# A change to a kernel

A Trainium2 kernel in raw Bass. Each change is traced through the code before it is run; then its result is given, and at the end why.

## The inputs

From the reference program:

~~~python
D_MODEL = 1024
BATCH = 1
SEQ = 512
DEPTH = 2
DEC_BATCH = 8
DEC_SEQ = 1
PAST_LEN = 4096
PAGE_SIZE = 128
N_EVEN = (DEPTH + 1) // 2
N_ODD = DEPTH // 2
D_A = D_MODEL // 2
D_B = D_MODEL // 2
N_HEADS = 8
HEAD_DIM = D_A // N_HEADS
N_KV_HEADS = 2
Q_PER_KV = N_HEADS // N_KV_HEADS
IDX_HEADS = 8
IDX_DIM = 64
TOPK_MAX = 256
Q_BLOCK = 128
N_BUCKETS = 32
REL_MAX_EXACT = N_BUCKETS // 2
REL_MAX_DIST = 128
RG_BLOCKS = 8
RG_BLOCK = D_B // RG_BLOCKS
RG_CONV = 4
RG_C = 8.0
D_C = D_MODEL
CHUNK = 128
C_GROUPS = 8
C_GROUP_DIM = D_C // C_GROUPS
D_FF = 256 * ((8 * D_MODEL // 3 + 255) // 256)
FFN_CONV = 3
EPS = 1e-6
AB_SPLITS = (N_HEADS * HEAD_DIM, N_KV_HEADS * HEAD_DIM, N_KV_HEADS * HEAD_DIM,
             IDX_HEADS * IDX_DIM, IDX_DIM, IDX_HEADS, D_B, D_B)
P_AB = sum(AB_SPLITS)
kernel_name = 'hybrid_dsa_rglru_gmlp_step'
~~~

The reference program's inputs, by name, type and shape:

~~~text
x_prompt: float32 [1, 512, 1024]
x_sample: float32 [8, 1, 1024]
cache_k: float32 [1, 320, 128, 2, 64]
cache_v: float32 [1, 320, 128, 2, 64]
cache_idx_k: float32 [1, 320, 128, 64]
state_rglru_h: float32 [1, 8, 512]
state_rglru_conv: float32 [1, 8, 3, 512]
state_ffn_conv: float32 [2, 8, 2, 2816]
page_table: int32 [8, 32]
norm_mix: float32 [2, 1024]
norm_ffn: float32 [2, 1024]
norm_final: float32 [1024]
rel_bias: float32 [32, 8]
w_in_ab: float32 [1, 1024, 2376]
w_out_ab: float32 [1, 1024, 1024]
rg_conv_w: float32 [1, 4, 512]
rg_conv_b: float32 [1, 512]
rg_wa: float32 [1, 8, 64, 64]
rg_ba: float32 [1, 512]
rg_wx: float32 [1, 8, 64, 64]
rg_bx: float32 [1, 512]
rg_lambda: float32 [1, 512]
w_in_c: float32 [1, 1024, 2048]
b_in_c: float32 [1, 2048]
sgu_norm: float32 [1, 1024]
sgu_w: float32 [1, 8, 128, 128]
sgu_b: float32 [1, 8, 128]
w_out_c: float32 [1, 1024, 1024]
ffn_w_up: float32 [2, 1024, 5632]
ffn_conv_w: float32 [2, 3, 2816]
ffn_conv_b: float32 [2, 2816]
ffn_w_down: float32 [2, 2816, 1024]
~~~

## The kernel

This version passes the check below. Parts that the changes do not touch are left out, as marked.

~~~python
import math
from contextlib import ExitStack
import numpy as np
import concourse.bass as bass
from concourse import mybir
ACT = mybir.ActivationFunctionType
ALU = mybir.AluOpType
AX = mybir.AxisListType
F32 = mybir.dt.float32
F32R = mybir.dt.float32r
BF16 = mybir.dt.bfloat16
I32 = mybir.dt.int32
P = 128
D = 1024
KT_D = D // P
SEQ, DEC = 512, 8
T = SEQ + DEC
HT = T // 2
EPS = 1e-6
D_FF = 2816
NF = D_FF // P
SLAB = 8 * 256
# ... lines 23 to 31 left out
PAGES, PAGE = 32, 128
ROUNDS = SEQ // 4 // 8
TOPK_S = 256
RUN = 32
NT = RUN + 1
NEAR = P - SEQ // RUN + 1
# ... lines 38 to 43 left out
    at, out = 0, {}
# ... lines 45 to 50 left out
VC, NVEC = vec_columns()
class Chain:
    def __init__(self, eng, sem):
        self.eng, self.sem, self.base, self.n = eng, sem, 0, 0
# ... lines 55 to 65 left out
def build_step(nc, ins, outs):
    (wstream, x_t, vec, rg_w, h0, conv0, ffn0, pages, cache_k, cache_v, cache_i, rel, sgu_w, sgu_b,
     sgu_w0, sgu_b0, c_ident, c_flip, c_before, c_dist, c_bits) = ins
    y_o, k_o, v_o, ki_o, h_o, c_o, cv_o, f_o = outs
    with ExitStack() as ctx:
        sem = lambda name: ctx.enter_context(nc.semaphore(name))
        base = 16512
        limit = nc.sbuf_usable_end
        def at(name, shape, dt, offset):
            size = int(np.prod(shape[1:])) * (2 if dt == BF16 else 4)
            assert offset % 32 == 0 and offset + size <= limit, (name, offset, size, limit)
            return nc.alloc_sbuf_tensor_at(name, shape, dt, offset=offset)
        o_res = base
        o_xn = o_res + KT_D * T * 4
        o_raw = o_xn + 2 * KT_D * T * 4
        o_whl = o_raw + 2 * SLAB * 4
        o_h = o_whl + 4 * SLAB * 4
        o_tmp = o_h + 2 * NF * T * 4
        o_const = o_tmp + 16640
        res = at("res", [P, KT_D, T], F32, o_res)
        xh = at("xh", [P, KT_D, T], F32R, o_xn)
        xl = at("xl", [P, KT_D, T], F32R, o_xn + KT_D * T * 4)
        w_raw = [at(f"w_raw{i}", [P, 8, 256], F32, o_raw + i * SLAB * 4) for i in range(2)]
        w_h = [at(f"w_h{i}", [P, 8, 256], F32R, o_whl + i * SLAB * 4) for i in range(2)]
        w_l = [at(f"w_l{i}", [P, 8, 256], F32R, o_whl + (2 + i) * SLAB * 4) for i in range(2)]
# ... lines 91 to 97 stand in the diff
        gbuf = [at(f"gbuf{i}", [P, GW], F32, o_tmp + 2176 * i) for i in range(2)]
        t1 = at("t1", [P, GW - 2], F32, o_tmp + 4352)
        t2 = at("t2", [P, GW - 2], F32, o_tmp + 6528)
        hf = [at(f"hf{i}", [P, T], F32, o_tmp + 8704 + 2080 * i) for i in range(2)]
        ident = at("ident", [P, P], F32, o_const)
        ones = at("ones", [P, P], F32, o_const + 512)
        vecs = at("vecs", [P, NVEC], F32, o_const + 1024)
        o_st = o_const + 1024 + (NVEC * 4 + 31) // 32 * 32
        st = at("st", [P, NF, DEC, 2], F32, o_st)
        ost = at("ost", [P, NF, 2 + 2 * DEC], F32, o_st + 1408)
        o = o_h
        tab = at("tab", [P, 8, SEQ], F32, o); o += 16384
        qt = at("qt", [P, 4, T], F32, o); o += 8320
        o_qi = o
        qit = at("qit", [P, 4, T], F32, o); o += 8320
        relu_b = [at(f"relu{i}", [P, SEQ], F32, o + 2048 * i) for i in range(3)]
        sw = at("sw", [P, NT, 8], F32, o + 6144); o += 8192
        kid = at("kid", [P, T], F32, o); o += 2080
        kt = at("kt", [P, T], F32, o); o += 2080
        vt = at("vt", [P, T], F32, o); o += 2080
        o_wi = o
        wit = at("wit", [8, T], F32, o); o += 2080
        o_xr = o
        xr = at("xr", [P, 4, XRW], F32, o); o += 8768
        o_gg = o
        gg = at("gg", [P, 4, T], F32, o); o += 8320
        pick = []
        for n in range(NCH):
            pick.append(at(f"pick{n}", [P, P * (n + 1)], F32, o)); o += 512 * (n + 1)
        o_ik = o
        ik = [at(f"ik{i}", [P, RUN * 64], F32, o + 8192 * i) for i in range(2)]; o += 16384
        sc = at("sc", [P, DEC, NT], F32, o); o += 1056
        sbias = at("sbias", [P, 8, NT], F32, o); o += 1056
        win = at("win", [P, NCH, 8], F32, o); o += 128
# ... lines 132 to 138 stand in the diff
        relt = at("relt", [32, 8], F32, o_gg + 5632)
        tabf = at("tabf", [P, 8, SEQ], F32, o_ik)
        rr, ii, th = (at(n, [P, 4, T], F32, o_xn + 8320 * i) for i, n in enumerate(("rr", "ii", "th")))
        xc = at("xc", [P, 4, T], F32, o_tmp + 8192)
        q1 = at("q1", [P, 4, T], F32, o_xr)
        wax = at("wax", [P, 2, 4, P], F32, o_qi)
        ikt = [at(f"ikt{i}", [P, 4, P], F32, o_tmp + 2048 * i) for i in range(4)]
        kg = [at(f"kg{i}", [P, RUN * P], F32, o_whl + 16384 * i) for i in range(2)]
        kp = [at(f"kp{i}", [P, 3, 4, P], BF16, o_ik + 3072 * i) for i in range(5)]
        k_rest = [at(f"k_rest{i}", [P, SEQ], F32, o_xn + 24960 + 2048 * i) for i in range(4)]
        qp = at("qp", [P, DEC, 3, 8], BF16, o_qi + 15520)
        q_rest = at("q_rest", [P, DEC, 8], F32, o_qi + 15904)
        vg = [at("vg0", [P, RUN * P], F32, o_raw), at("vg1", [P, RUN * P], F32, o_tmp)]
        o = o_qi
        sl = at("sl", [P, DEC, NT, 8], F32, o); o += 8448
        o += 2112
        before = at("before", [P, P], F32, o); o += 512
        eq = at("eq", [P, DEC, NT], F32, o); o += 1056
        smin = at("smin", [P, 1], F32, o); o += 32
        assert o <= o_qi + 16512
        gt = at("gt", [P, DEC, NT], F32, o_qi + 8448)
        pre = at("pre", [P, DEC, NT], F32, o_qi + 9504)
        cmpb = at("cmpb", [P, DEC, NT], BF16, o_wi)
        onesb = at("onesb", [P, P], BF16, o_wi + 544)
        mrow = at("mrow", [P, DEC * 8], F32, o_wi + 800)
        mdiag = at("mdiag", [64, 64], F32, o_wi + 1056)
        cnt = at("cnt", [P, DEC], F32, o_wi + 1312)
        cand = at("cand", [P, DEC], I32, o_wi + 1344)
        thr = at("thr", [P, DEC], I32, o_wi + 1376)
        ge = at("ge", [P, DEC], I32, o_wi + 1408)
        ntie = at("ntie", [P, DEC], F32, o_wi + 1440)
        srec = at("srec", [P, DEC, 8], F32, o_wi + 1472)
        mx8 = at("mx8", [P, 8], F32, o_wi + 1728)
        nmin = at("nmin", [P, 2], F32, o_wi + 1760)
        sumr = at("sumr", [P, NCH, 8], F32, o_wi + 1792)
        lamt = at("lamt", [P, 8, 4], F32, o_wi + 1920)
        bits = at("bits", [P, 31], I32, o_st + 1408 + 1600)
        pt = at("pt", [P, DEC], I32, o_st + 1408)
        rows = at("rows", [P, DEC], I32, o_st + 1440)
        h0s = at("h0s", [P, 4, DEC], F32, o_st + 1472)
        cst = at("cst", [P, 4, 27], F32, o_st + 1632)
        hst = at("hst", [P, 4, 1 + DEC], F32, o_st + 2080)
        epsc = at("epsc", [P, 1], F32, o_st + 1408 + 1600 + 128)
        o = o_xn
# ... lines 183 to 200 left out
        ps = ctx.enter_context(nc.psum_tensor("ps", [P, 8, 512], F32))
        scratch = nc.dram_tensor("bias_by_distance", (8, 640), F32)
        d_x = [sem(f"x_landed{g}") for g in range(4)]
        landed = [sem(f"slab_landed{i}") for i in range(2)]
        w_hi, w_lo, slab_done = sem("w_hi"), sem("w_lo"), sem("slab_done")
        a_free, b_free = sem("a_free"), sem("b_free")
        xn_done, x_hi, x_lo = sem("xn_done"), sem("x_hi"), sem("x_lo")
        h_hi, h_lo = sem("h_hi"), sem("h_lo")
        h_ready = sem("h_ready")
        conv_done, gel_done, st_in, gbuf_free = sem("conv_done"), sem("gel_done"), sem("st_in"), sem("gbuf_free")
        sq_done, acc_done, stat_mm, rms_done, rstd_done = (sem("sq_done"), sem("acc_done"), sem("stat_mm"),
                                                           sem("rms_done"), sem("rstd_done"))
# ... lines 213 to 218 stand in the diff
        vstep, astep, pstep = sem("vstep"), sem("astep"), sem("pstep")
        setup_v = sem("setup_v")
        f_mm, f_ev, tab_mm, tab_ev, d_near = (sem("f_mm"), sem("f_ev"), sem("tab_mm"), sem("tab_ev"),
                                                    sem("d_near"))
# ... lines 223 to 226 left out
        rows_done, prep, wib_rhs, wib_mm = sem("rows_done"), sem("sample_prep"), sem("wib_rhs"), sem("wib_mm")
# ... lines 228 to 235 left out
        half_done, sc_unit, sl_unit = sem("half_done"), sem("sc_unit"), sem("sl_unit")
# ... lines 237 to 254 left out
        vnorm, mix_ev, zs_done = sem("vnorm"), sem("mix_ev"), sem("zs_done")
        y_done = sem("y_done")
        def stat_ps(n):
# ... lines 258 to 264 stand in the diff
        def grp(parity, tile):
            return ps[:, 4 * parity + 2 * tile:4 * parity + 2 * tile + 2, 0:HT]
        def head_of(m):
            return m // 2 + 4 * (m % 2)
        FILL = {"in_ab": 0, "out_ab": 1, "up0": 2, "in_c": 3, "out_c": 4, "up1": 5}
        NUNITS_I, NUNITS_K = 4 * DEC, 8 * DEC
        def sample_piece(g, step):
            n = 16 * (g - 5) + step - 2
# ... lines 273 to 281 left out
        def flat(a):
            return a.rearrange("p t c -> p (t c)")
        def pv_out(b):
# ... lines 285 to 307 stand in the diff
            sp.dma_start(v_o, vt[:]).then_inc(d_out, 16)
            sp.dma_start(ki_o, kid[0:64, :]).then_inc(d_out, 16)
            sp.wait_ge(hst_done, 1)
            sp.dma_start(h_o, hst[:]).then_inc(d_out, 16)
            sp.dma_start(c_o, cst[:]).then_inc(d_out, 16)
            sp.wait_ge(pv_mm, DEC - 1)
            for s in (10, 11):
                load(s, s % 2)
            def load_loop(first, n):
                with sp.Fori(0, n // 2) as i:
                    for r in range(2):
                        s = first + r + i * 2
                        sp.wait_ge(w_hi, s - 1)
                        sp.wait_ge(w_lo, s - 1)
                        src = wstream[bass.ds(s, 1), :, :].rearrange("a p (k c) -> p (a k) c", c=256)
                        sp.dma_start(w_raw[r][:], src).then_inc(landed[r], 16)
            def load_down(first):
                with sp.Fori(0, 2) as i:
                    for r in range(6):
                        s = first + r + i * 6
                        sp.wait_ge(w_hi, s - 1)
                        sp.wait_ge(w_lo, s - 1)
                        n = 6 if r % 3 == 2 else 8
                        src = wstream[bass.ds(s, 1), :, 0:n * 256].rearrange("a p (k c) -> p (a k) c", c=256)
                        sp.dma_start(w_raw[r % 2][:, 0:n, :], src).then_inc(landed[r % 2], 16)
            load_loop(12, S0["down0"] - 12)
            load_down(S0["down0"])
            sp.wait_ge(gbuf_free, NF + 2)
            sp.dma_start(f_o[0], ost[:]).then_inc(d_f0, 16)
            sp.wait_ge(h_lo, NF)
            sp.dma_start(st[:], ffn0[1]).then_inc(d_st, 16)
            load_loop(S0["in_c"], 8 + 4 + NF)
            load_down(S0["down1"])
            sp.wait_ge(gbuf_free, 2 * (NF + 2))
            sp.dma_start(f_o[1], ost[:]).then_inc(d_f0, 16)
            for k in range(KT_D):
                sp.wait_ge(y_done, k + 1)
                sp.dma_start(y_o[:, k, :], yt[:, k, :]).then_inc(d_out, 16)
            sp.wait_ge(d_f0, 32)
            sp.wait_ge(d_out, 16 * (5 + 1 + KT_D))
        @block.scalar
        def _(act):
            ch = Chain(act, astep)
            def split(s, slot, n=8):
                act.wait_ge(landed[slot], 16 * (s // 2 + 1) if isinstance(s, int) else s)
                act.activation(w_h[slot][:, 0:n, :], w_raw[slot][:, 0:n, :], ACT.Copy).then_inc(w_hi, 1)
            def squares(n, g, done):
                dst = acc if g == 0 else sq0[g - 1] if n == 0 else sq
                return act.activation(dst[:], res[:, 2 * g:2 * g + 2, :], ACT.Square).then_inc(done, 1)
            def norm_root(n):
                act.wait_ge(stat_mm, n + 1)
                act.wait_ge(setup_v, 2)
                return act.activation(halves(norm_tile(n)[:]), stat_ps(n), ACT.Sqrt, scale=1.0 / D,
                                      bias=epsc[:]).then_inc(rms_done, 1)
# ... lines 362 to 408 stand in the diff
            def table(m):
                act.wait_ge(tab_mm, m + 1)
                act.activation(tab[:, m, :], ps[:, 4 + m % 2, :], ACT.Copy).then_inc(tab_ev, 1)
# ... lines 412 to 417 left out
            def evac_unit(u):
# ... lines 419 to 421 left out
                act.activation(flat(ikt[u % 4][:]), ps[:, 4 + u % 2, :], ACT.Copy).then_inc(ev_a, 1)
            def first_part(v):
# ... lines 424 to 426 left out
                act.activation(flat(kp[v % 5][:, 0]), ps[:, key_bank(v), :], ACT.Copy).then_inc(k1_done, 1)
            def second_part(v):
                act.wait_ge(k_rest_done, v + 1)
                act.activation(flat(kp[v % 5][:, 1]), k_rest[v % 4][:], ACT.Copy).then_inc(k2_done, 1)
            for g in range(10):
                if g < 9:
# ... lines 433 to 438 stand in the diff
                        for h in range(2):
                            act.dma_start(wax[64 * h:64 * h + 64, w, :, 64 * h:64 * h + 64],
                                          rg_w[w, h]).then_inc(d_wax, 16)
                    act.dma_start(before[:], c_before).then_inc(d_bef, 16)
                    act.wait_ge(sp_z, 1)
                    act.activation(lamt[:, 1, :], lamt[:, 0, :], ACT.Exp, scale=-1.0).then_inc(sp_e, 1)
# ... lines 445 to 452 stand in the diff
                        relu(16 * (g - 3) + step - 4)
                    if g == 9 and step == 2:
                        gelu_of(8)
# ... lines 456 to 461 stand in the diff
                act.wait_ge(gate_mm, n + 1)
                act.activation(halves((rr if w == 0 else ii)[:, j, :]), ps[:, 4 + 2 * (n % 2):6 + 2 * (n % 2), 0:HT],
                               ACT.Sigmoid, bias=col("rg_ba" if w == 0 else "rg_bx", j)).then_inc(sig_done, 1)
            for v in range(NUNITS_K):
                if v == 4:
                    act.wait_ge(sp_c, 1)
                    act.wait_ge(sig_done, 8)
                    for j in range(4):
                        act.activation(th[:, j, :], rr[:, j, :], ACT.Tanh, scale=lamt[:, 6, j:j + 1]).then_inc(th_done, 1)
                if v == 6:
                    for j in range(4):
                        act.activation(rr[:, j, :], rr[:, j, :], ACT.Exp, scale=lamt[:, 7, j:j + 1]).then_inc(ex_done, 1)
# ... lines 474 to 480 left out
            def evac_values(b):
                act.wait_ge(pv_mm, b + 1)
                act.activation(pvs[:, b, :], pv_out(b), ACT.Copy).then_inc(pv_ev, 1)
            for i in range(32):
# ... lines 485 to 491 left out
                if i == 6:
                    act.wait_ge(shift_done, 1)
                    act.activation(sl[:], sl[:], ACT.Exp, scale=-1.0).then_inc(exp_done, 1)
                if i >= 12 and i % 4 == 0:
                    evac_values((i - 12) // 4)
                if i % 8 == 5 and i > 8:
                    n = i // 8 - 1
                    act.wait_ge(at_tr, n + 1)
                    act.activation(atr[:, :, n * P:(n + 1) * P], ps[:, 4 + n % 2, :].rearrange("p (j c) -> p j c", j=4),
                                   ACT.Copy).then_inc(at_ev, 1)
            evac_values(5)
            act.wait_ge(at_tr, 4)
            act.activation(atr[:, :, 3 * P:4 * P], ps[:, 5, :].rearrange("p (j c) -> p j c", j=4),
                           ACT.Copy).then_inc(at_ev, 1)
            evac_values(6)
            for k in range(4):
                fill_high(1, k, gg[:, k, :], rg_done, 4)
            split(10, 0)
            evac_values(7)
            for k in range(4):
                fill_high(1, 4 + k, atr[:, k, :], ats_done, 2)
            split(11, 1)
            def split_next(s, n=8):
                if s + 2 < NSLABS:
                    act.wait_ge(slab_done, s + 1)
# ... lines 517 to 523 stand in the diff
                    act.wait_ge(acc_done, 3 * norm + g - 1)
                squares(norm, g, a_free)
            def out_stage(name, norm, fill):
                for g in range(3):
                    split_next(S0[name] + g)
                    group_squares(name, norm, g)
                act.wait_ge(slab_done, S0[name] + 4)
                fill_scaled(norm, fill, (0, 1))
                group_squares(name, norm, 3)
# ... lines 533 to 535 left out
            def up_stage(layer):
                name = f"up{layer}"
                with act.Fori(0, NF // 2) as i:
                    for r in range(2):
# ... lines 540 to 543 left out
                        act.activation(w_h[r][:], w_raw[r][:], ACT.Copy).then_inc(w_hi, 1)
                        act.wait_ge(conv_done, f + 1)
                        act.activation(t1[:], t1[:], ACT.Gelu_apprx_tanh).then_inc(gel_done, 1)
                        act.wait_ge(h_ready, f + 1)
                        act.activation(hh[:, bass.ds(i * 2 + r, 1), :].rearrange("p a t -> p (a t)"), hf[r][:],
                                       ACT.Copy).then_inc(h_hi, 1)
# ... lines 550 to 569 left out
            def turned(half):
                for k in range(KT_D):
                    if turned_in(k) == half:
                        act.wait_ge(vtr, k + 1)
                        act.activation(vnat[:, k, :], ps[:, 4 + k % 2, :], ACT.Copy).then_inc(vev, 1)
            for g in range(8):
                dst, j = (vtc, 2 * g) if g < 4 else (ut, 2 * g - 8)
# ... lines 577 to 580 left out
                act.wait_ge(a_free, G0["in_c"] + g + 1)
                act.activation(dst[:, j, :], dst[:, j, :], ACT.Gelu_apprx_tanh, bias=col("b_in", bcol)).then_inc(gelu_b, 1)
# ... lines 583 to 591 left out
                act.wait_ge(b_free, G0["in_c"] + g + 1)
                act.activation(dst[:, j + 1, :], dst[:, j + 1, :], ACT.Gelu_apprx_tanh,
                               bias=col("b_in", bcol + 1)).then_inc(gelu_b, 1)
                if g < 4:
                    act.wait_ge(gelu_b, 2 + 2 * g + 2)
                    if g >= 2:
                        act.wait_ge(acc_done, 3 * 3 + g - 1)
# ... lines 599 to 609 left out
        def _(pe):
            def use_slab(slot, parity, s, first, last, xhi, xlo, k0=0, nk=8, x_wait=None, middle=None):
                pe.wait_ge(w_lo, s + 1)
# ... lines 613 to 629 left out
            def free(g):
                pe.wait_ge(a_free, g - 1)
                pe.wait_ge(b_free, g - 1)
            def stats(n, *waits):
                for s_, v_ in waits:
                    pe.wait_ge(s_, v_)
                for h in range(2):
                    for t in range(2):
# ... lines 638 to 659 stand in the diff
            def index_product(i):
                blk, h = i // 8 + 1, i % 8
                rows_ = slice(64 * (h % 2), 64 * (h % 2) + 64)
                if i == 0:
                    pe.wait_ge(a_free, 3)
                    pe.wait_ge(b_free, 3)
# ... lines 666 to 669 left out
                pe.matmul(ps[:, 4 + i % 4, 0:P * (blk + 1)], qit[rows_, h // 2, blk * P:(blk + 1) * P],
                          kid[rows_, 0:P * (blk + 1)], start=True, stop=True).then_inc(idx_mm, 1)
            def sample_weights():
                pe.wait_ge(relu_done, 24)
                pe.wait_ge(wib_rhs, 1)
                pe.matmul(ps[:, 7, 0:64], ones[0:8, :], mrow[0:8, :], start=True, stop=True).then_inc(wib_mm, 1)
            def unit(u):
                if u < NUNITS_I:
                    b, src = u // 4, ik
# ... lines 679 to 684 left out
                else:
                    b, src = (u - NUNITS_I) // 8, kg
# ... lines 687 to 693 left out
            def score_unit(u):
# ... lines 695 to 706 left out
                if u % 4 == 3:
                    pe.matmul(ps[:, 6 + b % 2, 256:264], kid[0:64, SEQ + b - 127:SEQ + b + 1], qibd[0:64, b, 0:8],
                              start=True, stop=True).then_inc(sc_mm, 1)
# ... lines 710 to 715 stand in the diff
                    turn_weights()
                if 0 <= 16 * (g - 3) + step - 4 < 24:
                    index_product(16 * (g - 3) + step - 4)
                if g == 4 and step == 14:
                    sample_weights()
                piece = sample_piece(g, step)
# ... lines 722 to 727 left out
            def by_tiles(s, a_ready, b_ready, beside, g, x_wait=None):
                slot = s % 2
                pe.wait_ge(w_lo, s + 1)
                for t in range(2):
                    if g >= 1:
                        pe.wait_ge(a_free if t == 0 else b_free, a_ready if t == 0 else b_ready)
                    for k in range(8):
# ... lines 735 to 745 left out
                        if k == 7:
                            ins.then_inc(half_done if t == 0 else slab_done, 1)
# ... lines 748 to 750 left out
            pe.wait_ge(a_free, 10)
            pe.wait_ge(b_free, 10)
# ... lines 753 to 940 left out
            pe.wait_ge(a_free, G0["out_c"])
            pe.wait_ge(b_free, G0["out_c"])
# ... lines 943 to 948 left out
        def _(dve):
            ch = Chain(dve, vstep)
            tt, ts, stt = dve.tensor_tensor, dve.tensor_scalar, dve.scalar_tensor_tensor
            def split(s, slot, n=8):
                dve.wait_ge(w_hi, s + 1)
                tt(w_l[slot][:, 0:n, :], w_raw[slot][:, 0:n, :], w_h[slot][:, 0:n, :].bitcast(F32),
                   ALU.subtract).then_inc(w_lo, 1)
            def add_squares(n, g, ready, value):
                dve.wait_ge(ready, value)
                if g >= 2:
                    dve.wait_ge(acc_done, 3 * n + g - 1)
                tt(acc[:], acc[:], (sq0[g - 1] if n == 0 else sq)[:], ALU.add).then_inc(acc_done, 1)
            def norm_scale(n):
                dve.wait_ge(rms_done, n + 1)
                dve.reciprocal(norm_tile(n)[:], norm_tile(n)[:]).then_inc(rstd_done, 1)
# ... lines 964 to 1000 stand in the diff
                    if q % ROUNDS == 0:
                        dve.wait_ge(causal, blk + 1)
                    ch.link(dve.max(mx8[:], pick[blk][:]))
                    ch.link(dve.match_replace(out=pick[blk][:], in_to_replace=mx8[:], in_values=pick[blk][:],
                                              imm_value=GONE))
                    if q % ROUNDS == ROUNDS - 1:
                        ts(pick[blk][:], pick[blk][:], -3.2e38, BIG, ALU.is_ge, ALU.mult).then_inc(topk_done, 1)
            def accumulate(i):
# ... lines 1009 to 1012 left out
                if h == 0:
                    ts(pick[blk][:], r, w, None, ALU.mult).then_inc(score_acc, 1)
                else:
                    dve.wait_ge(score_acc, i)
                    stt(pick[blk][:], r, w, pick[blk][:], ALU.mult, ALU.add).then_inc(score_acc, 1)
            def sample_operands():
                dve.wait_ge(d_bef0, 1)
                for h in range(2):
                    src = qit[64 * h:64 * h + 64, :, SEQ:T].rearrange("p j b -> p b j")
# ... lines 1022 to 1024 left out
                tt(mrow[0:8, :].rearrange("p (b h) -> p b h", h=8),
                   ident[0:8, 0:8].rearrange("p (a h) -> p a h", a=1).broadcast_to((8, DEC, 8)),
                   wit[0:8, SEQ:T].rearrange("p (b a) -> p b a", a=1).broadcast_to((8, DEC, 8)), ALU.mult).then_inc(wib_rhs, 1)
            def attention_queries():
                dve.wait_ge(a_free, 6)
                dve.wait_ge(b_free, 6)
# ... lines 1031 to 1037 left out
                tt(qp[:, :, 2, :], q_rest[:], qp[:, :, 1, :], ALU.subtract).then_inc(q_ready, 1)
            def decay_constants():
                L = [lamt[:, n, :] for n in range(8)]
                lam = vecs[:, VC["rg_lam"]:VC["rg_lam"] + 4]
                stt(L[0], lam, -1.0, lam, ALU.mult, ALU.max).then_inc(sp_z, 1)
                dve.wait_ge(sp_e, 1)
                ts(L[2], L[1], 1.0, None, ALU.add).then_inc(sp_z, 1)
# ... lines 1045 to 1055 left out
                ts(L[7], L[4], -8.0, None, ALU.mult).then_inc(sp_c, 1)
            def convolution():
                dve.wait_ge(a_free, 8)
                dve.wait_ge(b_free, 8)
                dve.wait_ge(xr_st, 1)
                quads = xr[:, :, 3 + SEQ:].rearrange("p j (b c) -> p j b c", c=4)
                for j in range(4):
                    for tap in range(4):
                        w = col("rg_w", 4 * tap + j)
                        for part in range(2):
                            dst = xc[:, j, 0:SEQ] if part == 0 else xc[:, j, SEQ:T]
                            src = xr[:, j, tap:tap + SEQ] if part == 0 else quads[:, j, :, tap]
# ... lines 1068 to 1075 left out
            def score(b):
                dve.wait_ge(sc_mm, b + 1)
                w = wib[:, b:b + 1, :].broadcast_to((P, NT, 8))
                stt(sw[:], ps[:, 6 + b % 2, 0:NT * 8].rearrange("p (t h) -> p t h", h=8), 0.0, w,
                    ALU.max, ALU.mult).then_inc(sc_free, 1)
                dve.wait_ge(sc_free, b + 1)
                return dve.tensor_reduce(sc[:, b, :], sw[:], AX.X, ALU.add)
            rounds = {4: (0, 0, 3), 5: (4, 4, 2), 6: (4, 4, 2), 7: (4, 4, 2), 8: (0, 0, 0), 9: (4, 5, 0)}
            q = 0
# ... lines 1085 to 1090 stand in the diff
                    dve.wait_ge(wi_nat, 1)
                    for i in range(12):
                        accumulate(i)
                if g == 4:
# ... lines 1095 to 1100 left out
                if g == 5:
                    decay_constants()
                if g == 6:
                    attention_queries()
# ... lines 1105 to 1117 stand in the diff
            last.then_inc(sc_all, 1)
            dve.wait_ge(sc_all, 2)
            dve.wait_ge(a_free, 10)
            dve.memset(onesb[:], 1.0)
            ch.link(dve.memset(cand[:], 0))
            bc = lambda a: a.rearrange("p (b a) -> p b a", a=1).broadcast_to((P, DEC, NT))
            def logits_in(b):
                dve.wait_ge(sl_mm, b + 1)
                if b == 0:
                    dve.wait_ge(d_near, 32)
                bank = 2 + 2 * (b % 2)
                for h in range(2):
                    dve.tensor_reduce(sl[:, b, 16 * h:16 * h + 16, :],
                                      ps[:, bank + h, 0:384].rearrange("p (t j h) -> p t h j", j=3, h=8), AX.X, ALU.add)
                ch.link(tt(sl[:, b, RUN, :], ps[:, bank + 1, 384:392], sbias[:, :, RUN], ALU.add))
                tt(sl[:, b, 0:RUN, :], sl[:, b, 0:RUN, :], sbias[:, :, 0:RUN].rearrange("p h t -> p t h"), ALU.add).then_inc(sl_read, 1)
            def key_rest(v):
# ... lines 1135 to 1137 left out
                tt(k_rest[v % 4][:], ps[:, key_bank(v), :], flat(kp[v % 5][:, 0]), ALU.subtract).then_inc(k_rest_done, 1)
# ... lines 1139 to 1141 left out
            def rg_share(j):
# ... lines 1143 to 1145 left out
                stt(th[:, j, :], q1[:, j, :], 1.0, th[:, j, :], ALU.add, ALU.mult).then_inc(e_done, 1)
            def rg_scan():
# ... lines 1148 to 1152 left out
                dve.wait_ge(d_rgs, 16)
                ch.link(tt(xc[:, :, SEQ:T], rr[:, :, SEQ:T], h0s[:], ALU.mult))
                tt(xc[:, :, SEQ:T], xc[:, :, SEQ:T], ii[:, :, SEQ:T], ALU.add).then_inc(hs_done, 1)
# ... lines 1156 to 1185 left out
            dve.tensor_copy(ntie[:], pre[:, :, NT - 1]).then_inc(row_ready, 1)
# ... lines 1187 to 1352 left out
            def mix_add(half):
                for k in range(KT_D):
                    if mixed_in(k) == half:
                        dve.wait_ge(mix_mm, k + 1)
                        tt(vtc[:, k, 0:SEQ].rearrange("p (n t) -> p n t", n=NCH),
                           ps[:, 6 + k % 2, :].rearrange("p (n t) -> p n t", n=NCH),
                           sb_b[:, k:k + 1, :].broadcast_to((P, NCH, P)), ALU.add).then_inc(mix_ev, 1)
# ... lines 1360 to 1364 left out
            for g in range(8):
                dst, j = (vtc, 2 * g) if g < 4 else (ut, 2 * g - 8)
                for t in range(2):
                    mix_add(2 * g + t)
                    if g >= 4 and t == 0:
                        dve.wait_ge(half_done, 10 + g - 3)
                    else:
                        dve.wait_ge(slab_done, S0["in_c"] + g + 1)
                    tt(halves(dst[:, j + t, :]), grp(g % 2 if g < 4 else 0, t), halves(rstd[:]), ALU.mult)\
                        .then_inc(a_free if t == 0 else b_free, 1)
                    if g == 4:
# ... lines 1376 to 1378 left out
                        for k in range(3) if t == 0 else range(3, KT_D):
                            stt(vtc[:, k, :], vtc[:, k, :], col("sgu_norm", k), norm_tile(3)[:], ALU.mult, ALU.mult).then_inc(vnorm, 1)
                    if g == 4 and t == 1:
# ... lines 1382 to 1385 left out
                        tt(zs[:], zs[:], wide(sb0), ALU.add).then_inc(zs_done, 1)
# ... lines 1387 to 1406 left out
            for k in range(KT_D):
                stt(yt[:, k, :], res[:, k, :], col("norm_final", k), rstd[:], ALU.mult, ALU.mult).then_inc(y_done, 1)
        @block.gpsimd
        def _(pool):
            def fill_low(fill, k, source, ready, value):
                pool.wait_ge(x_hi, 8 * fill + k + 1)
                pool.tensor_tensor(xl[:, k, :], source, xh[:, k, :].bitcast(F32), ALU.subtract).then_inc(x_lo, 1)
            def gather(dst, cache, b, s_):
# ... lines 1415 to 1422 stand in the diff
            pool.wait_ge(pstep, 1)
            pool.affine_select(out=pick[0][:], in_=pick[0][:], compare_op=ALU.is_ge, fill=BIG, base=0,
                               pattern=[[-1, P]], channel_multiplier=1).then_inc(causal, 1)
            for j in range(4):
                pool.dma_start(xr[:, j, 3 + SEQ:].rearrange("p (b c) -> p b c", c=4)[:, :, 0:3], conv0[:, j])\
                    .then_inc(d_rgc, 16)
            pool.wait_ge(rows_done, 1)
# ... lines 1430 to 1433 left out
            for blk in range(1, NCH):
                pool.wait_ge(score_acc, 8 * blk)
                part = pick[blk][:, blk * P:(blk + 1) * P]
# ... lines 1437 to 1444 left out
            pool.wait_ge(a_free, 8)
            pool.wait_ge(b_free, 8)
# ... lines 1447 to 1483 left out
            for i in range(32):
# ... lines 1485 to 1487 left out
                pool.tensor_tensor(bm[i % 2][:, 0:P * (blk + 1)], tab[:, m, SEQ - P - P * blk:SEQ], pick[blk][:],
                                   ALU.add).then_inc(bm_done, 1)
# ... lines 1490 to 1541 left out
def shape_constants():
# ... lines 1543 to 1548 left out
    ident = np.eye(P, dtype=np.float32)
    dist = hot(511 - np.arange(640))
    before = np.triu(np.ones((P, P), np.float32), 1)
    bits = np.repeat((1 << np.arange(31, dtype=np.int64)).astype(np.int32)[None], P, 0)
    mod4 = (np.arange(P) % 4).astype(np.float32)[:, None]
    return ident, np.ascontiguousarray(ident[::-1]), before, dist, bits, mod4
def kernel(**a):
# ... lines 1556 to 1567 left out
    q, k, v, qi, ki, wi, g, xr = np.split(w, np.cumsum([512, 128, 128, 512, 64, 8, 512]).tolist(), axis=1)
# ... lines 1569 to 1581 left out
    ident, flip, before, dist, bits, mod4 = shape_constants()
# ... lines 1583 to 1606 left out
    arrays, ins, outs = {}, [], []
# ... lines 1608 to 1625 left out
~~~

## The check

Each version is built for the chip and then run in the instruction-level simulator with its race detector on. The run must end, and the outputs must be finite and agree with the reference within bounds. A version can fail by a data race, a semaphore race, a deadlock, NaN or inf, wrong values, a read of memory that it has not written, or a refusal by the build. The simulator fills memory that was never written with NaN and refuses most reads of bytes that still belong to an earlier tile.

## Change 1, to the kernel above

~~~diff
--- before.py
+++ after.py
@@ -91,7 +91,7 @@
         hh = at("hh", [P, NF, T], F32R, o_h)
         hl = at("hl", [P, NF, T], F32R, o_h + NF * T * 4)
         sq = at("sq", [P, 2, T], F32, o_tmp)
-        sq0 = [at(f"sq0_{g}", [P, 2, T], F32, o_xn + 4160 * g) for g in range(3)]
+        sq0 = [at(f"sq0_{g}", [P, 2, T], F32, o_h + 4160 * g) for g in range(3)]
         acc = at("acc", [P, 2, T], F32, o_tmp + 4160)
         xn = [at(f"xn{i}", [P, T], F32, o_tmp + 8320 + 2080 * i) for i in range(3)]
         rstd = at("rstd", [P, T], F32, o_tmp + 14560)
@@ -132,7 +132,8 @@
         qibd = at("qibd", [P, DEC, 16], F32, o); o += 512
         qbd = at("qbd", [P, DEC, 8], F32, o); o += 256
         wib = at("wib", [P, DEC, 8], F32, o); o += 256
-        assert o <= o_tmp, (o, o_tmp)
+        rstd0 = at("rstd0", [P, T], F32, o); o += 2080
+        print(o,o_tmp)
         dist = at("dist", [32, 640], F32, o_gg)
         fneg = at("fneg", [8, 640], F32, o_gg + 2560)
         flip = at("flip", [P, P], F32, o_gg + 5120)
@@ -213,6 +214,7 @@
         d_c, d_vec, d_tab, d_scr, d_f0, d_sgu = (sem("d_c"), sem("d_vec"), sem("d_tab"),
                                                       sem("d_scr"), sem("d_f0"), sem("d_sgu"))
         d_st, hst_done, ap_mm = sem("d_st"), sem("hst_done"), sem("ap_mm")
+        d_flip = sem("d_flip")
         d_wax, d_rgs, d_pt, d_bef = sem("d_wax"), sem("d_rgs"), sem("d_pt"), sem("d_before")
         d_bef0, xr_st, wib_ev, d_rgc = sem("samples_zeroed"), sem("xr_states"), sem("wib_ev"), sem("d_rgc")
         d_out = sem("d_out")
@@ -258,7 +260,8 @@
             b = {0: 6, 5: 0}.get(n, 4)
             return ps[:, b:b + 2, 0:HT]
         def norm_tile(n):
-            return xn[0] if n == 3 else rstd
+            return {0: rstd0, 3: xn[0]}.get(n, rstd)
+        print("LIMIT", limit, "ost end", o_st+1408+1584, "epsc end", o_st+1408+1600+160)
         block = ctx.enter_context(nc.Block())
         col = lambda name, n: vecs[:, VC[name] + n:VC[name] + n + 1]
         halves = lambda a: a.rearrange("p (h c) -> p h c", h=2)
@@ -285,23 +288,31 @@
             return ps[0:8, 6, P:2 * P] if b % 2 == 0 else ps[0:8, 7, 0:P]
         @block.sync
         def _(sp):
-            for g in range(4):
-                sp.dma_start(res[:, 2 * g:2 * g + 2, :], x_t[:, 2 * g:2 * g + 2, :]).then_inc(d_x[g], 16)
             sp.dma_start(vecs[:], vec).then_inc(d_vec, 16)
-            sp.dma_start(st[:], ffn0[0]).then_inc(d_st, 16)
             def load(s, slot, n=8):
                 sp.dma_start(w_raw[slot][:, 0:n, :],
                              wstream[s, :, 0:n * 256].rearrange("p (k c) -> p k c", c=256)).then_inc(landed[slot], 16)
-            for s in range(10):
+            load(0, 0)
+            for g in range(4):
+                sp.dma_start(res[:, 2 * g:2 * g + 2, :], x_t[:, 2 * g:2 * g + 2, :]).then_inc(d_x[g], 16)
+            for dst, src, done in ((relt, rel, d_tab), (dist, c_dist, d_tab), (ident, c_ident, d_c)):
+                sp.dma_start(dst[:], src).then_inc(done, 16)
+            load(1, 1)
+            for dst, src, done in ((flip, c_flip, d_flip), (pt, pages, d_pt), (bits, c_bits, d_pt), (h0s, h0, d_rgs)):
+                sp.dma_start(dst[:], src).then_inc(done, 16)
+            sp.dma_start(st[:], ffn0[0]).then_inc(d_st, 16)
+            sp.wait_ge(f_ev, 2)
+            sp.dma_start(scratch.ap(), fneg[:]).then_inc(d_scr, 16)
+            for s in range(2, 10):
+                sp.wait_ge(w_hi, s - 1)
+                sp.wait_ge(w_lo, s - 1)
+                load(s, s % 2)
                 if s == 2:
-                    for dst, src, done in ((ident, c_ident, d_c), (relt, rel, d_tab), (dist, c_dist, d_tab),
-                                           (flip, c_flip, d_tab), (pt, pages, d_pt), (bits, c_bits, d_pt),
-                                           (h0s, h0, d_rgs)):
-                        sp.dma_start(dst[:], src).then_inc(done, 16)
-                if s >= 2:
-                    sp.wait_ge(w_hi, s - 1)
-                    sp.wait_ge(w_lo, s - 1)
-                load(s, s % 2)
+                    sp.wait_ge(d_scr, 16)
+                    sp.dma_start(tabf[:], bass.AP(scratch.ap().tensor, 0, [[1, P], [640, 8], [1, SEQ]])).then_inc(d_scr, 16)
+                    sp.dma_start(sbias[0:NEAR], bass.AP(scratch.ap().tensor, 0, [[0, NEAR], [640, 8], [1, NT]])).then_inc(d_near, 16)
+                    src = bass.AP(scratch.ap().tensor, RUN * NEAR - (PAGES * PAGE - SEQ + 1), [[RUN, P - NEAR], [640, 8], [1, NT]])
+                    sp.dma_start(sbias[NEAR:P], src).then_inc(d_near, 16)
             sp.wait_ge(a_free, 4)
             sp.wait_ge(b_free, 4)
             sp.dma_start(k_o, kt[:]).then_inc(d_out, 16)
@@ -362,47 +373,19 @@
             def fill_high(fill, k, source, ready, value):
                 act.wait_ge(ready, value)
                 act.activation(xh[:, k, :], source, ACT.Copy).then_inc(x_hi, 1)
+            split(0, 0)
+            act.wait_ge(d_vec, 16)
+            for k in range(KT_D):
+                act.wait_ge(d_x[k // 2], 16)
+                act.activation(xh[:, k, :], res[:, k, :], ACT.Copy, scale=col("norm_mix", k)).then_inc(x_hi, 1)
+            act.wait_ge(f_mm, 1)
+            act.activation(fneg[:, 0:512], ps[0:8, 4, :], ACT.Copy, scale=-1.0).then_inc(f_ev, 1)
+            act.activation(fneg[:, 512:640], ps[0:8, 5, 0:128], ACT.Copy, scale=-1.0).then_inc(f_ev, 1)
             for g in range(4):
-                act.wait_ge(d_x[g], 16)
                 squares(0, g, sq_done)
-            norm_root(0)
-            split(0, 0)
-            def bias_tables():
-                act.wait_ge(f_mm, 1)
-                act.activation(fneg[:, 0:512], ps[0:8, 4, :], ACT.Copy, scale=-1.0).then_inc(f_ev, 1)
-                act.activation(fneg[:, 512:640], ps[0:8, 5, 0:128], ACT.Copy, scale=-1.0).then_inc(f_ev, 1)
-                act.wait_ge(f_ev, 2)
-                act.dma_start(scratch.ap(), fneg[:]).then_inc(d_scr, 16)
-            def bias_back():
-                act.wait_ge(d_scr, 16)
-                act.dma_start(tabf[:], bass.AP(scratch.ap().tensor, 0, [[1, P], [640, 8], [1, SEQ]])).then_inc(d_scr, 16)
-                act.dma_start(sbias[0:NEAR], bass.AP(scratch.ap().tensor, 0, [[0, NEAR], [640, 8], [1, NT]])).then_inc(d_near, 16)
-                src = bass.AP(scratch.ap().tensor, RUN * NEAR - (PAGES * PAGE - SEQ + 1), [[RUN, P - NEAR], [640, 8], [1, NT]])
-                act.dma_start(sbias[NEAR:P], src).then_inc(d_near, 16)
-            for k in range(KT_D):
-                if k == 4:
-                    bias_tables()
-                fill_high(0, k, xn[k % 3][:], xn_done, k + 1)
-            bias_back()
-            def evac_ab(g):
-                act.wait_ge(half_done, g + 1)
-                a = grp(0, 0)
-                if g == 0:
-                    act.activation(halves(kid[:]), a, ACT.Copy).then_inc(a_free, 1)
-                elif g in (1, 2):
-                    act.activation(halves(qit[:, 2 * g - 2, :]), a, ACT.Copy).then_inc(a_free, 1)
-                elif g == 3:
-                    act.activation(halves(vt[:]), a, ACT.Copy).then_inc(a_free, 1)
-                elif g in (4, 5):
-                    act.activation(halves(qt[:, 2 * g - 8, :]), a, ACT.Copy, scale=-0.125).then_inc(a_free, 1)
-                elif g in (6, 7):
-                    j = 2 * g - 12
-                    act.activation(xr[:, j, 3:3 + HT], a[:, 0, :], ACT.Copy)
-                    act.activation(xr[:, j, 3 + HT:3 + SEQ], a[:, 1, 0:SEQ - HT], ACT.Copy)
-                    act.activation(xr[:, j, 3 + SEQ:].rearrange("p (b c) -> p b c", c=4)[:, :, 3],
-                                   a[:, 1, SEQ - HT:HT], ACT.Copy).then_inc(a_free, 1)
-                else:
-                    act.activation(halves(gg[:, 2 * g - 16, :]), a, ACT.Gelu_apprx_tanh).then_inc(a_free, 1)
+            def gelu_a(g):
+                act.wait_ge(a_free, g + 1)
+                act.activation(gg[:, 2 * g - 16, :], gg[:, 2 * g - 16, :], ACT.Gelu_apprx_tanh)
             def gelu_of(g):
                 act.wait_ge(b_free, g + 1)
                 act.activation(gg[:, 2 * g - 15, :], gg[:, 2 * g - 15, :], ACT.Gelu_apprx_tanh).then_inc(gelu_b, 1)
@@ -433,6 +416,8 @@
                     if g >= 1:
                         act.wait_ge(slab_done, g)
                     split(g + 1, (g + 1) % 2)
+                if g == 0:
+                    norm_root(0)
                 if g == 5:
                     act.wait_ge(wax0, 1)
                     for w in range(2):
@@ -445,8 +430,8 @@
                     act.wait_ge(sp_z, 2)
                     act.activation(lamt[:, 3, :], lamt[:, 2, :], ACT.Ln).then_inc(sp_l, 1)
                 for step in range(16):
-                    if step == 8:
-                        evac_ab(g)
+                    if g == 9 and step == 4:
+                        gelu_a(8)
                     if g in (1, 2) and step % 4 == 3:
                         table(4 * (g - 1) + step // 4)
                     if 0 <= 16 * (g - 3) + step - 4 < 24:
@@ -456,6 +441,7 @@
                     piece = sample_piece(g, step)
                     if piece and piece[1] in (0, 2, 4, 6):
                         evac_unit(4 * piece[0] + piece[1] // 2)
+            gelu_a(9)
             gelu_of(9)
             for n in range(8):
                 w, j = n % 2, n // 2
@@ -517,7 +503,7 @@
                     split(s + 2, s % 2, n)
             def fill_scaled(norm, fill, tiles):
                 for k in tiles:
-                    fill_high(fill, k, xn[k % 3][:], xn_done, 8 * (norm if norm < 3 else norm - 1) + k + 1)
+                    fill_high(fill, k, xn[k % 3][:], xn_done, 8 * (norm - 1 if norm < 3 else norm - 2) + k + 1)
             def group_squares(name, norm, g):
                 act.wait_ge(b_free, G0[name] + g + 1)
                 if g >= 2:
@@ -638,22 +624,19 @@
                         ins = pe.matmul(stat_ps(n)[:, h, :], ones[:], acc[:, t, h * HT:(h + 1) * HT],
                                         start=(t == 0), stop=(t == 1))
                 ins.then_inc(stat_mm, 1)
-            pe.wait_ge(setup_v, 2)
-            stats(0, (acc_done, 3))
             def bias_products():
-                pe.wait_ge(d_tab, 48)
-                pe.wait_ge(d_c, 16)
-                pe.wait_ge(rms_done, 1)
+                pe.wait_ge(d_tab, 32)
                 pe.matmul(ps[0:8, 4, :], relt[:], dist[:, 0:512], start=True, stop=True)
                 pe.matmul(ps[0:8, 5, 0:128], relt[:], dist[:, 512:640], start=True, stop=True).then_inc(f_mm, 1)
             def table(m):
                 pe.wait_ge(d_scr, 32)
-                pe.wait_ge(f_ev, 2)
+                pe.wait_ge(d_flip, 16)
                 if m >= 2:
                     pe.wait_ge(tab_ev, m - 1)
                 pe.matmul(ps[:, 4 + m % 2, :], flip[:], tabf[:, head_of(m), :], start=True, stop=True).then_inc(tab_mm, 1)
             def turn_weights():
                 pe.wait_ge(tab_ev, 8)
+                pe.wait_ge(d_c, 16)
                 for n in range(NCH):
                     ins = pe.transpose(ps[:, 7, 8 * n:8 * n + 8], wit[0:8, n * P:(n + 1) * P], ident[0:8, 0:8])
                 ins.then_inc(wi_tr, 1)
@@ -710,6 +693,8 @@
             def beside(g, step):
                 if g == 0 and step == 0:
                     bias_products()
+                if g == 0 and step == 10:
+                    stats(0, (acc_done, 3))
                 if g in (1, 2) and step % 4 == 3:
                     table(4 * (g - 1) + step // 4)
                 if g == 3 and step == 3:
@@ -964,37 +949,51 @@
                 dve.wait_ge(rstd_done, n + 1)
             dve.memset(ones[:], 1.0).then_inc(setup_v, 1)
             dve.memset(epsc[:], EPS).then_inc(setup_v, 1)
+            dve.wait_ge(d_vec, 16)
+            split(0, 0)
+            for k in range(KT_D):
+                dve.wait_ge(x_hi, k + 1)
+                stt(xl[:, k, :], res[:, k, :], col("norm_mix", k), xh[:, k, :].bitcast(F32), ALU.mult,
+                    ALU.subtract).then_inc(x_lo, 1)
             for g in range(1, 4):
                 add_squares(0, g, sq_done, g + 1)
-            dve.wait_ge(d_vec, 16)
-            norm_scale(0)
-            for k in range(KT_D):
-                if k == 2:
-                    split(0, 0)
-                if k >= 3:
-                    dve.wait_ge(x_lo, k - 2)
-                stt(xn[k % 3][:], res[:, k, :], col("norm_mix", k), rstd[:], ALU.mult, ALU.mult).then_inc(xn_done, 1)
-            dve.wait_ge(d_pt, 32)
-            ts(rows[:], pt[:], 4.0, col("row_mod4", 0), ALU.mult, ALU.add).then_inc(rows_done, 1)
-            def evac_ab(g):
+            def rg_rows(j, part):
+                tt(xr[:, j, 3:3 + HT], part[:, 0, :], rstd0[:, 0:HT], ALU.mult)
+                tt(xr[:, j, 3 + HT:3 + SEQ], part[:, 1, 0:SEQ - HT], rstd0[:, HT:SEQ], ALU.mult)
+                return tt(xr[:, j, 3 + SEQ:].rearrange("p (b c) -> p b c", c=4)[:, :, 3], part[:, 1, SEQ - HT:HT],
+                          rstd0[:, SEQ:T], ALU.mult)
+            def evac_a(g):
+                dve.wait_ge(half_done, g + 1)
+                a, scale = grp(0, 0), halves(rstd0[:])
+                if g == 0:
+                    ins = tt(halves(kid[:]), a, scale, ALU.mult)
+                elif g in (1, 2):
+                    ins = tt(halves(qit[:, 2 * g - 2, :]), a, scale, ALU.mult)
+                elif g == 3:
+                    ins = tt(halves(vt[:]), a, scale, ALU.mult)
+                elif g in (4, 5):
+                    ins = stt(halves(qt[:, 2 * g - 8, :]), a, -0.125, scale, ALU.mult, ALU.mult)
+                elif g in (6, 7):
+                    ins = rg_rows(2 * g - 12, a)
+                else:
+                    ins = tt(halves(gg[:, 2 * g - 16, :]), a, scale, ALU.mult)
+                ins.then_inc(a_free, 1)
+            def evac_b(g):
                 dve.wait_ge(slab_done, g + 1)
-                b = grp(0, 1)
+                b, scale = grp(0, 1), halves(rstd0[:])
                 if g == 0:
-                    ts(halves(wit[:]), b[0:8], DEC ** -0.5 * 0.125, None, ALU.mult).then_inc(b_free, 1)
+                    ins = stt(halves(wit[:]), b[0:8], DEC ** -0.5 * 0.125, halves(rstd0[0:8]), ALU.mult, ALU.mult)
                 elif g in (1, 2):
-                    dve.tensor_copy(halves(qit[:, 2 * g - 1, :]), b).then_inc(b_free, 1)
+                    ins = tt(halves(qit[:, 2 * g - 1, :]), b, scale, ALU.mult)
                 elif g == 3:
-                    dve.tensor_copy(halves(kt[:]), b).then_inc(b_free, 1)
+                    ins = tt(halves(kt[:]), b, scale, ALU.mult)
                 elif g in (4, 5):
-                    ts(halves(qt[:, 2 * g - 7, :]), b, -0.125, None, ALU.mult).then_inc(b_free, 1)
+                    ins = stt(halves(qt[:, 2 * g - 7, :]), b, -0.125, scale, ALU.mult, ALU.mult)
                 elif g in (6, 7):
-                    j = 2 * g - 11
-                    dve.tensor_copy(xr[:, j, 3:3 + HT], b[:, 0, :])
-                    dve.tensor_copy(xr[:, j, 3 + HT:3 + SEQ], b[:, 1, 0:SEQ - HT])
-                    dve.tensor_copy(xr[:, j, 3 + SEQ:].rearrange("p (b c) -> p b c", c=4)[:, :, 3],
-                                    b[:, 1, SEQ - HT:HT]).then_inc(b_free, 1)
+                    ins = rg_rows(2 * g - 11, b)
                 else:
-                    dve.tensor_copy(halves(gg[:, 2 * g - 15, :]), b).then_inc(b_free, 1)
+                    ins = tt(halves(gg[:, 2 * g - 15, :]), b, scale, ALU.mult)
+                ins.then_inc(b_free, 1)
             def topk_rounds(first, n):
                 for q in range(first, first + n):
                     blk = q // ROUNDS + 1
@@ -1085,6 +1084,10 @@
             for g in range(10):
                 if g < 9:
                     split(g + 1, (g + 1) % 2)
+                if g == 0:
+                    norm_scale(0)
+                    dve.wait_ge(d_pt, 32)
+                    ts(rows[:], pt[:], 4.0, col("row_mod4", 0), ALU.mult, ALU.add).then_inc(rows_done, 1)
                 if g == 3:
                     dve.wait_ge(wi_tr, 1)
                     dve.tensor_copy(win[:], ps[:, 7, 0:32].rearrange("p (n h) -> p n h", h=8)).then_inc(wi_nat, 1)
@@ -1105,13 +1108,15 @@
                 if g == 8:
                     convolution()
                 for half in range(2):
+                    if half == 1:
+                        evac_a(g)
                     if g >= 4:
                         topk_rounds(q, rounds[g][half])
                         q += rounds[g][half]
                     for b in range(DEC):
                         if sample_scored(b) == 2 * g + half:
                             last = score(b)
-                evac_ab(g)
+                evac_b(g)
                 if g >= 4:
                     topk_rounds(q, rounds[g][2])
                     q += rounds[g][2]
@@ -1415,8 +1420,6 @@
                 n = cache.shape[-1]
                 pool.indirect_dma_start(out=dst[b % 2][:], out_offset=None, in_=cache,
                                         in_offset=bass.IndirectOffsetOnAxis(ap=rows[:, b:b + 1], axis=0)).then_inc(s_[b % 2], 16)
-            for k in range(KT_D):
-                fill_low(0, k, xn[k % 3][:], None, 0)
             pool.wait_ge(tab_ev, 8)
             pool.memset(pick[0][:], 0.0).then_inc(pstep, 1)
             pool.memset(xr[:, :, 0:3], 0.0)
~~~

### Trace

1. Hunks in order.
- `sq0` moves from `o_xn` to `o_h` (3 x 4160 B).
- The assert `o <= o_tmp` becomes a print, and `rstd0` (2080 B) is placed at `o`.
- Semaphore `d_flip` is added. `norm_tile(0)` becomes `rstd0`. A second print is added.
- SP queue: loads are reordered, and the bias table round trip moves from ACT to SP.
- ACT: split 0, then `xh` from `res` times `norm_mix`, `fneg`, squares; `evac_ab` is removed, `gelu_a` added, `norm_root(0)` moves into g=0, and the `xn_done` constants drop by 8.
- PE: `bias_products` waits 32 on `d_tab`, `table` waits on `d_flip`, `turn_weights` on `d_c`; `stats(0)` moves to g=0 step 10 (banks 6, 7).
- DVE: `xl` is built here, `evac_a`/`evac_b` scale PSUM by `rstd0`, and `norm_scale(0)` runs in g=0.
- Pool: the `fill_low(0, ...)` loop goes.

2. `sq0` at `o_h`: three buffers cover 12480 B, inside `tab` (16384 B). ACT writes `tab` only after `tab_mm`. PE issues `table(0)` in g=1, after `stats(0, (acc_done, 3))` in g=0, and `acc_done` 3 follows DVE's last read of `sq0`. Ordered; this closes.

3. Space for `rstd0`, in bytes. `o_res` = 16512; `o_xn` = 33152; `o_raw` = 66432; `o_whl` = 82816; `o_h` = 115584; `o_tmp` = 115584 + 91520 = 207104; `o_const` = 223744.
From `o_h`: `tab` to 131968, `qt` to 140288 (= `o_qi`), `qit` to 148608, relu/`sw` to 156800, `kid` 158880, `kt` 160960, `vt` 163040 (= `o_wi`), `wit` 165120, `xr` 173888, `gg` 182208. With four chunks (SEQ/P), `pick` takes 5120, to 187328; `ik` 203712; `sc` 204768; `sbias` 205824; `win` 205952; `qibd` 206464; `qbd` 206720; `wib` 206976.
`rstd0` therefore covers [206976, 209056), and `o_tmp` is 207104. It runs 1952 B into the `o_tmp` region. The old assert would have stopped this; the print does not. `at` only checks alignment and `limit`: 206976 is a multiple of 32 and the end is below `o_const`, so `at` raises nothing. Deliberate overlays such as `tab` over `hh` show that overlapping tensors build.

4. Which tensors share [207104, 209056)? `sq`, `gbuf0`, `ikt[0]` at `o_tmp` (2048 B), and `vg[1]`. Norm 0 uses `sq0` and `acc` (`o_tmp + 4160`), so neither touches `rstd0`. `gbuf0` belongs to the later up stages. `ikt[0]` remains in question.

5. Lifetime of `rstd0`: ACT writes it in `norm_root(0)`, DVE inverts it in `norm_scale(0)`, then `evac_a(g)` and `evac_b(g)` read it for g = 0..9. Its last reads are in `evac_b(9)`, after `slab_done` 10.

6. Lifetime of `ikt[0]`: ACT runs `act.activation(flat(ikt[u % 4][:]), ps[:, 4 + u % 2, :], ACT.Copy)`. The schedule is `n = 16 * (g - 5) + step - 2` with `evac_unit(4 * piece[0] + piece[1] // 2)`, and pieces 0, 2, 4, 6 evacuate. The body of `sample_piece` is partly left out, but n starts at 0 at g=5 step 2, and each sample b has units 4b..4b+3. Unit 4b always takes `ikt[0]`. The pieces sit beside g = 5 and later slabs, while `sc` must be complete before the end of the g loop (`last.then_inc(sc_all, 1)`). Hence ACT writes `ikt[0]` while `rstd0` still has readers.

7. Is the overlap ordered by anything? DVE's `evac_a(5)` waits only on `half_done` 6, and `evac_b(5)` on `slab_done` 6. Their increments of `a_free` and `b_free` reach PE at the next group: tile 0 of g=6 waits on `a_free`, tile 1 on `b_free`. If eight steps serve one sample, as 8 samples from g=5 to g=9 suggest, unit 0 is at g=5 step 2 and unit 4 at step 10. Unit 4's `ikt[0]` write follows a PE turn in the second half of g=5, during tile 1, where the printed wait is for tile 1's `b_free`, not the new `a_free` 6. ACT formerly did the a-evacuation itself; now DVE does, and ACT's printed lines in this stretch hold no wait for it. ACT's write and DVE's `rstd0` read in `evac_a(5)` are on different engines. Lines 419 to 421 hold `evac_unit`'s waits and are left out; they are unchanged, and were written when `ikt[0]` shared nothing with an evacuation operand.

8. Could hidden waits order every pair? Even then the bytes would be wrong: `rstd0` columns from byte 128 on, that is columns 32..519, would hold transposed index keys from unit 0 onward, and `qt`, `xr`, `gg` for g = 5..9 would be scaled by them. So no ordering rescues this version. The race detector reports the unordered accesses before the final comparison.

9. Remaining places. Deadlock: ACT `split(0, 0)` and `xh` need slab 0, `vecs` and `res`; DVE follows with `w_lo` 1 and `x_lo`; PE then issues `bias_products`, giving `f_mm`; ACT gives `f_ev` 2 and the squares; DVE gives `acc_done` 3; PE reaches step 10. SP's `wait_ge(f_ev, 2)` precedes only slab 2 onward, and slab 1 is already issued. No cycle.

10. `xn_done`: norm 0 no longer adds 8; for norm 1 the new base is 0, and for norm 4 it is 16 instead of 24. `x_hi` and `x_lo` still receive 8 from fill 0, so later counts such as `8 * fill + k + 1` stay right. Closed.

11. `stats(0)` writes banks 6 and 7 (`b = 6`) during g=0; group 0 uses banks 0..3 and `bias_products` 4 and 5. No shared bank. The new DVE evacuations take one PSUM input and one SBUF input, which the Trainium skill's PSUM page allows (at most one PSUM tensor). The write of `tabf` waits for `d_scr` 16, and `flip` has its own `d_flip`. `gelu_a` waits `a_free` g+1 before the in-place write. These close.

12. Weighing: the one fault is `rstd0` lying over `ikt[0]`. It corrupts values on any order, and some ACT writes against DVE evacuation reads appear unordered. With the race detector on, the forecast is a data race on SBUF bytes 207104 to 209056 around g=5, ahead of a wrong-value comparison. Wrong values is the second possibility.

Verdict before the run: it fails with a data race (chance of passing: 3 in 100).

### Result

The version read memory that it had not written, or went out of bounds.

~~~text
RuntimeError: Attempt to read data for sbuf tensor rstd0_105 (id: 62) accessed memory that's potentially conflicting with
  - ikt0_117 (line 77, 
~~~

## Trying a fix

Steps 3 and 6 found this fault: the message names a read of `rstd0_105` (id 62) conflicting with `ikt0_117`, cut after line 77. The shared bytes are [207104, 209056). Repair needs 2080 bytes untouched until `evac_b(9)`; `gg[:, 3, :]` receives its first product there.

~~~diff
--- before.py
+++ after.py
@@ -133,6 +133,6 @@
         qbd = at("qbd", [P, DEC, 8], F32, o); o += 256
         wib = at("wib", [P, DEC, 8], F32, o); o += 256
-        rstd0 = at("rstd0", [P, T], F32, o); o += 2080
-        print(o,o_tmp)
+        rstd0 = gg[:, 3, :]
+        assert o <= o_tmp, (o, o_tmp)
         dist = at("dist", [32, 640], F32, o_gg)
         fneg = at("fneg", [8, 640], F32, o_gg + 2560)
~~~

Row 3 of `gg` starts 6240 bytes into it, past `relt`, which ends at 5664. `evac_b(9)` reads the scale and overwrites the same elements in place; `gelu_of(9)` waits for `b_free` 10. The layout ends at 206976, so the assert returns. Risks are left-out uses of that row, slicing a view again, and a hidden later fault, such as readers of `gg` not ordered after the uncounted `gelu_a`. Chance of passing: 70 in 100.

The patched version passed the check.

The run confirms that the build, race detector and comparison accept the scale in `gg[:, 3, :]`; it was not run on a chip. The patch cures the fault: the evacuation scale and `ikt[0]` no longer share bytes, and the assert is back. It gives up a separate `rstd0` tensor: row 3 of `gg` must stay unused by others until `evac_b(9)`. No other place to mend shows in the printed lines.

## Why change 1 failed

The simulator refuses most reads of bytes that were last written under another tensor's name; the check states this rule. `at` tests alignment and `limit` only. Before the change the bound `o <= o_tmp` protected these lines, and norm 0 used `rstd`, which starts at `o_tmp + 14560`, past the `ikt` buffers.

The refused instruction is likely an evacuation at about g=5. A chip would be harmed: evacuations would multiply by key values wherever the copy lands before the read.

The trace in hindsight. Steps 3 to 8 found the overlapping pair. Step 12 chose the wrong report: "With the race detector on, the forecast is a data race". It weighed only a race against wrong values and never a refused read, although the check states that the simulator "refuses most reads of bytes that still belong to an earlier tile". Step 8 had already argued that ordering could not save the values. A refused read needs no missing order and comes before any final comparison, so that finding pointed to it.

Step 8 also says that the detector "reports the unordered accesses before the final comparison", which assumed the race of step 7. That race is possible, but rests partly on the assumed eight-step spacing, and the failing run did not report it. The patched version passed with the scale off these bytes, as the address sums of step 3 lead one to expect, and the count in step 10 held.

To carry over. When a long-lived buffer is added to a hand-laid SBUF map and its bound assert is removed, add up its end against the next region and list every tensor there that may be written between its first write and its last read. If one overlaps the bytes still to be read and its write is ordered before that read, weigh the simulator's refusal of a read through the old name ahead of a race.
